# A change to a kernel

A Trainium2 kernel in raw Bass. Each change is traced through the code before it is run; then its result is given, and at the end why.

## The inputs

From the reference program:

~~~python
D_MODEL = 1024
BATCH = 1
SEQ = 256
DEPTH = 2
N_META = 16
EPS = 1e-6
GATE_CLAMP = 1.0 - 1e-6
CONV_DIM = D_MODEL // 2
CONV_K = 31
MLA_HEADS = D_MODEL // 128
Q_RANK = D_MODEL // 4
KV_RANK = D_MODEL // 8
NOPE_DIM = 64
ROPE_DIM = 32
V_DIM = 64
QK_DIM = NOPE_DIM + ROPE_DIM
ROPE_BASE = 10000.0
Q_BLOCK = 128
HGRN_HEADS = D_MODEL // 256
HGRN_DK = 128
HGRN_DV = (D_MODEL // 2) // HGRN_HEADS
HGRN_CHUNK = 64
D_FF = 4 * D_MODEL
N_BRANCH = 3
SPLIT_SIZES = (
    2 * CONV_DIM,
    Q_RANK,
    KV_RANK,
    ROPE_DIM,
    HGRN_HEADS * HGRN_DK,
    HGRN_HEADS * HGRN_DK,
    HGRN_HEADS * HGRN_DV,
    HGRN_HEADS * HGRN_DV,
    N_BRANCH * D_MODEL,
)
SPLIT_POINTS = tuple(int(s) for s in np.cumsum(SPLIT_SIZES)[:-1])
N_IN = int(sum(SPLIT_SIZES))
DEEPNORM_ALPHA = (2.0 * DEPTH) ** 0.25
DEEPNORM_BETA = (8.0 * DEPTH) ** -0.25
LN_EPS = 1e-5
N_ATTN_HEADS = 8
REL_BUCKETS = 32
REL_MAX_DIST = 2048
A_HEADS = 8
A_HEAD_DIM = D_MODEL // 16
A_BLOCK = 128
def setup_inputs(seed=0):
    out = dict(first_inputs(seed))
    for name, value in second_inputs(seed + 1).items():
        if name != "x":
            out[name + "_2"] = value
    return out
def setup_inputs(seed=0):
    import zlib
    import numpy as np
    out = dict(_drawn_inputs(seed))
    spreads = {}
    factors = {'conv_ln_b': 4.386,
     'q_a_norm_g': 3.512,
     'q_norm_g': 3.492,
     'k_norm_g': 3.84,
     'rel_bias_2': 4.632,
     'ab_conv_2': 2.825,
     'ab_head_norm_2': 34.105,
     'c_gate_b_2': 8.0,
     'c_cmp_pos_2': 4.663,
     'moe_br_g_2': 7.07,
     'moe_br_e_2': 26.068}
    for name, (base, spread) in spreads.items():
        noise = np.random.default_rng([zlib.crc32(name.encode()), seed]).standard_normal(out[name].shape)
        drawn = base * np.exp(spread * noise) if base else spread * noise
        out[name] = jnp.asarray(drawn.astype(out[name].dtype))
    for name, factor in factors.items():
        out[name] = (out[name] * factor).astype(out[name].dtype)
    return out
~~~

## The kernel

This version passes the check below. Parts that the changes do not touch are left out, as marked.

~~~python
from contextlib import ExitStack
import numpy as np
import concourse.bass as bass
from concourse import mybir
F32 = mybir.dt.float32
F32R = mybir.dt.float32r
I32 = mybir.dt.int32
ALU = mybir.AluOpType
ACT = mybir.ActivationFunctionType
AX = mybir.AxisListType
D = 1024
KT = D // 128
# ... lines 13 to 17 left out
TP = 288
EPS = 1e-6
CLAMP = 1.0 - 1e-6
CONV_K = 31
HEADS = 8
NOPE, ROPE, QK, VD = 64, 32, 96, 64
H4 = 4
SB, SS = 32, 4
NB = TP // SB
D_FF = 4 * D
FT = D_FF // 128
ALPHA = (2.0 * DEPTH) ** 0.25
LN_EPS = 1e-5
BUCKETS, MAX_DIST = 32, 2048
NCMP = (SEQ - 32) // 16 + 1
NEXP, EH = 16, D // 2
GROUP = NEXP // 4
EXPERT_CHUNKS = 12
GROUP_ROWS = GROUP * EXPERT_CHUNKS * 128
NEG = -1e30
A_SCALE, C_SCALE = 64 ** -0.5, 128 ** -0.5
CHUNK = 1024
RING = 4
ROUTED_RING = 6
SPLIT = 4
FH = FT // 2
def first_column(l):
    return N_META if l == DEPTH - 1 else 0
def feature_chunks(w):
    k, m = w.shape
    return w.reshape(k // 128, 128, m // 128, 128).transpose(2, 1, 0, 3).reshape(m // 128, 128, k)
def grouped(w, n):
    t = feature_chunks(w)
    return t.reshape(t.shape[0] // n, n, 128, -1).transpose(0, 2, 1, 3).reshape(-1, 128, n * t.shape[2])
def token_chunks(w):
    return w.reshape(4, 2, 128, 512).transpose(0, 2, 1, 3).reshape(4, 128, 1024)
def padded(a):
    out = np.zeros((a.shape[0], 128, CHUNK), np.float32)
    out[:, :, : a.shape[2]] = a
    return out
def weight_stream(i):
    out = []
    for l in range(DEPTH):
        w = i["w_in"][l]
        at = np.cumsum([0, 1024, 256, 128, 32, 512, 512, 512, 512, 3072])
        conv, cq, ckv, rope, hq, hf, hi, hg, gate = (w[:, at[j] : at[j + 1]] for j in range(9))
        c = feature_chunks(conv)
        out += [c.reshape(2, 4, 128, 1024).transpose(1, 0, 2, 3).reshape(8, 128, 1024)]
        out += [feature_chunks(hf), feature_chunks(hq), feature_chunks(hg), feature_chunks(hi)]
        out += [feature_chunks(cq), feature_chunks(ckv)]
        r = np.zeros((D, 128), np.float32)
# ... lines 69 to 79 stand in the diff
        for half in range(2):
            out += [f1[FH * half : FH * half + FH], f2[:, :, 2 * half : 2 * half + 2].transpose(0, 2, 1, 3).reshape(-1, 128, 1024)]
    w = i["ab_w_in_2"][0]
    part = lambda j: w[:, 512 * j : 512 * j + 512]
    out += [feature_chunks(part(0)), feature_chunks(part(1)), token_chunks(part(2))]
    out += [feature_chunks(part(3)), feature_chunks(part(4)), token_chunks(part(5)), feature_chunks(part(6))]
    out += [feature_chunks(i["ab_w_out_2"][0])]
    moe = lambda l: experts(i["moe_w_gate_2"][l], i["moe_w_up_2"][l], i["moe_w_down_2"][l])
    out += [moe(0)]
    w = i["c_w_in_2"][0]
    kv = w[:, D : D + 1536].reshape(D, 3, 2, 256)
    out += [feature_chunks(kv[:, 0].reshape(D, 512)), feature_chunks(w[:, :D])]
    out += [feature_chunks(kv[:, 1, 0]), feature_chunks(kv[:, 2, 0])]
    out += [token_chunks(kv[:, 1:, 1].reshape(D, 512))]
    w1 = [i["c_cmp_w1_2"][0, s].reshape(8, 4, 128, 256).transpose(0, 2, 1, 3).reshape(8, 128, 1024) for s in range(2)]
    w2 = padded(i["c_cmp_w2_2"][0].reshape(2, 2, 128, 128).transpose(2, 0, 1, 3).reshape(1, 128, 512))
    out += [w1[0], w1[1][:2], w2, w1[1][2:], w2, feature_chunks(i["c_w_out_2"][0]), moe(1)]
    return np.concatenate(out, axis=0)
def experts(gate, up, down):
    out = []
    for e in range(NEXP):
        out += [token_chunks(gate[e]), token_chunks(up[e]), down[e].reshape(4, 128, 1024)]
    return np.concatenate(out, axis=0)
def layout(widths):
    at, out = 0, {}
    for name, n in widths:
        out[name] = (at, n)
        at += n
    return out, at
PARAMS, NPAR = layout(
    [(f"{n}{l}", c) for l in range(DEPTH) for n, c in (
        ("norm1", 8), ("convw", 4 * CONV_K), ("convb", 4), ("clng", 4), ("clnb", 4), ("qa", 2), ("kva", 1),
        ("qn", 1), ("kn", 1), ("lb", 4), ("hn", 4), ("norm2", 8),
        ("lng0_", 8), ("lnb0_", 8), ("lng1_", 8), ("lnb1_", 8), ("router", KT * 20), ("rbias", 20))]
    + [("ibias", 1), ("fbias", 1), ("abconv", 8 * 4), ("abhead", 4), ("wif", KT * 8),
       ("pos", 64), ("wcg", KT * 24), ("cgbias", 24), ("rel", HEADS)])
CONSTS, NCONST = layout([
    ("ident", 128), ("flip", 128), ("ones", 128), ("causal", 528), ("logcount", 256), ("tri", SB),
    ("cos", T), ("sin", T), ("rank", 4), ("pick", 31), ("eps", 2), ("bucket", 384)])
KEPT = NCONST - 384
def parameters(i):
    out = np.zeros((128, NPAR), np.float32)
    def put(name, a):
        at, n = PARAMS[name]
        a = np.asarray(a, np.float32)
        a = a.reshape(a.shape[0], -1)
        out[: a.shape[0], at : at + n] = a
    col = lambda v: np.asarray(v).reshape(-1, 128).T
    turns = [None, None]
    for l in range(DEPTH):
        put(f"norm1{l}", col(i["norm1_g"][l]))
        put(f"convw{l}", i["conv_w"][l].reshape(CONV_K, 4, 128).transpose(2, 1, 0))
# ... lines 132 to 146 left out
        r = np.concatenate([i["moe_wr_g_2"][l], i["moe_wr_e_2"][l].transpose(1, 0, 2).reshape(D, 16)], axis=1)
        put(f"router{l}", r.reshape(KT, 128, 20).transpose(1, 0, 2))
        put(f"rbias{l}", np.concatenate([i["moe_br_g_2"][l], i["moe_br_e_2"][l].reshape(-1)])[None])
# ... lines 150 to 153 left out
    put("abconv", i["ab_conv_2"][0].reshape(4, 8, 128).transpose(2, 1, 0))
    put("abhead", col(i["ab_head_norm_2"][0]))
    put("wif", i["ab_w_in_2"][0][:, 3584:3592].reshape(KT, 128, 8).transpose(1, 0, 2))
    put("pos", i["c_cmp_pos_2"][0].transpose(2, 0, 1))
    put("wcg", i["c_w_in_2"][0][:, 2560:2584].reshape(KT, 128, 24).transpose(1, 0, 2))
# ... lines 159 to 161 left out
def constants():
    out = np.zeros((128, NCONST), np.float32)
    def put(name, a, row=0):
        at, n = CONSTS[name]
        out[row : row + a.shape[0], at : at + n] = a.reshape(a.shape[0], -1)
    p = np.arange(128)
    put("ident", np.eye(128))
    put("flip", np.eye(128)[::-1])
    put("ones", np.ones((128, 128)))
    put("causal", np.where(np.arange(528)[None] - 256 <= p[:, None], 0.0, NEG))
    d = p[:, None] + 128 - np.arange(256)[None]
    n = ((d <= 128).astype(int) + (d % 4 == 0) + (d % 16 == 0)) * (d >= 0)
    put("logcount", np.where(n > 0, np.log(np.maximum(n, 1)), NEG))
    put("tri", (np.arange(SB)[None] <= (p % SB)[:, None]).astype(float))
    half = ROPE // 2
    inv = 10000.0 ** (-np.arange(half, dtype=np.float32) / np.float32(half))
    ang = (np.arange(T, dtype=np.float32)[None] * inv.astype(np.float32)[:, None]).astype(np.float32)
    put("cos", np.concatenate([np.cos(ang)] * 2), NOPE)
    put("sin", np.concatenate([-np.sin(ang), np.sin(ang)]), NOPE)
    n = np.maximum(255 - np.arange(384), 0)
    exact = BUCKETS // 2
    large = exact + (np.log(np.maximum(n, 1) / exact) / np.log(MAX_DIST / exact) * (BUCKETS - exact)).astype(int)
    put("bucket", (np.where(n < exact, n, np.minimum(large, BUCKETS - 1))[None] == np.arange(BUCKETS)[:, None]).astype(float))
    put("pick", np.tile(np.eye(31)[15], (128, 1)))
    put("eps", np.tile([EPS, LN_EPS], (128, 1)))
    put("rank", np.tile([4.0, 3.0, 2.0, 1.0], (128, 1)))
    return out
class Lane:
    def __init__(self, eng, step):
        self.eng, self.step, self.count = eng, step, {}
    def __call__(self, ins, sem=None):
        sem = sem or self.step
        n = self.count[sem.name] = self.count.get(sem.name, 0) + 1
        ins.then_inc(sem, 1)
        self.eng.wait_ge(sem, n)
class Splits:
    def __init__(self):
        self.chunks, self.marks, self.known = [], {}, ()
        self.first, self.routed = {}, {}
        self.slot, self.turn, self.before, self.last = [], [], [], {}
        self.by_pool = []
    def place(self, routed):
        n = len(self.slot)
        slot = n % RING
        if routed:
            m = len(self.routed) % ROUTED_RING
            slot = m if m >= RING else (len(self.slot) - len(self.routed) + m) % RING
            self.routed[n] = routed
        before = self.last.get(slot)
        self.slot.append(slot)
        self.before.append(before)
        self.turn.append(1 if before is None else self.turn[before] + 1)
# ... lines 214 to 222 stand in the diff
        self.splits, self.split, self.next, self.paused = splits, split, 0, False
        self.ceilings = [splits.first["moe", l, "gate", 0, 0] for l in range(2)] + [len(splits.chunks)]
    def __call__(self, mark):
        while not self.paused and self.next < min(self.splits.limit(mark), self.ceilings[0]):
            self.one()
    def one(self):
        self.split(self.next, self.splits.chunks[self.next])
        self.next += 1
    def to(self, n):
        while self.next < n:
            self.one()
class Banks:
    def __init__(self, psum, full, free):
        self.psum, self.full, self.free = psum, full, free
        self.next, self.uses, self.of, self.held = 0, [0] * 8, {}, set()
    def hold(self, key, bank):
        self.of[key] = (bank, self.uses[bank])
        self.uses[bank] += 1
        self.held.add(bank)
    def take(self, pe, key, bank=None):
        while bank is None and self.next in self.held:
            self.next = (self.next + 1) % 8
        if bank is None:
            bank, self.next = self.next, (self.next + 1) % 8
        n = self.uses[bank]
        self.uses[bank] = n + 1
        assert key not in self.of, key
        self.of[key] = (bank, n)
        if n:
            pe.wait_ge(self.free[bank], n)
        return self.psum[:, bank, :]
    def tile(self, key):
        return self.psum[:, self.of[key][0], :]
    def filled(self, key):
        return self.full[self.of[key][0]]
    def await_(self, eng, key):
        b, n = self.of[key]
        eng.wait_ge(self.full[b], n + 1)
        return self.psum[:, b, :]
    def freed(self, key):
        return self.free[self.of[key][0]]
    def await_read(self, eng, key):
        b, n = self.of[key]
        eng.wait_ge(self.free[b], n + 1)
def build_program(nc, stream, params, consts, x_in, out, scratch):
    n_chunks = stream.shape[0] // 128
    with ExitStack() as ctx:
        def sb(name, *shape, dtype=F32, stack=ctx):
# ... lines 271 to 276 left out
        ring = sb("ring", RING, CHUNK)
        W_HI = sb("W_HI", SPLIT, CHUNK, dtype=F32R)
        W_LO = sb("W_LO", SPLIT, CHUNK, dtype=F32R)
# ... lines 280 to 290 left out
        size = 212000 // 4 - ((RING + 2 * SPLIT) * CHUNK + 5 * KT * T + 8 * TP + NPAR + KEPT + 16 * 256 + 2 * TP + 264 + 120 + 64)
# ... lines 292 to 396 left out
        PC = YAB[:, 0, :].rearrange("p (i h n) -> p i h n", i=2, h=HEADS)
        PCS = YAB[:, 1, :48].rearrange("p (a i h) -> p a i h", a=3, i=2)
# ... lines 399 to 419 left out
        def ring_slot(n):
            s = splits.slot[n]
            return ring[:, s, :] if s < RING else SQ[:, CHUNK * (s - RING) : CHUNK * (s - RING) + CHUNK]
# ... lines 423 to 425 left out
        def _(pe):
            state = {"n": 0, "held": None, "release": []}
            keys = {}
            def filled(done):
                splits.marks[keys.pop(done.name)] = (len(splits.chunks), state["n"])
# ... lines 431 to 449 left out
            def chunk(split=False, routed=None, by_pool=False):
# ... lines 451 to 455 left out
                if split:
                    i = len(splits.chunks)
                    splits.chunks.append(n)
                    splits.by_pool.append(by_pool)
                    pe.wait_ge(split_pool if by_pool else split_lo, splits.by_pool.count(by_pool))
                    return W_HI[:, i % SPLIT, :], W_LO[:, i % SPLIT, :]
# ... lines 462 to 467 left out
            def project(key, x, n=T, chunks=1, ready=None, by_pool=False):
                dst, done = take(*key)
                for c in range(chunks):
                    w = chunk(isinstance(x(0), tuple), by_pool=by_pool)
                    for k in range(KT):
                        last = c == chunks - 1 and k == KT - 1
# ... lines 474 to 476 left out
            def tokens(key, x, tiles):
                dsts = [take(*key, i) for i in range(len(tiles))]
                for c in range(4):
                    w = chunk(isinstance(x(0, 0, 128), tuple))
                    splits.marks[(*key, "chunks")] = (len(splits.chunks), state["n"])
# ... lines 482 to 503 left out
            hn_parts = lambda k: (HN_HI[:, k, :], HN_LO[k])
            def start():
                dst, done = take("bucket_bias")
                mm(dst[:HEADS, :384], PAR[:BUCKETS, PARAMS["rel"][0] : PARAMS["rel"][0] + HEADS], BUCKET[:BUCKETS, :], done=done)
                for l in range(DEPTH):
                    dst, done = take("router_offset", l)
                    mm(dst[:, :20], ones(1, 128), par(f"rbias{l}", 1), True, False)
                    for k in range(KT):
                        shift = par(f"lnb0_{l}")[:, k : k + 1].to_broadcast([128, 128])
                        mm(dst[:, :20], shift, par(f"router{l}")[:, 20 * k : 20 * k + 20], False, k == 7, done if k == 7 else None)
            def till(name, before):
                return lambda k: pe.wait_ge(sem(name), before + k + 1)
            def bias():
                pe.wait_ge(sem("hankel"), 16)
                for g in range(4):
                    dst, done = take("bias", g)
                    mm(dst[:, :], cst("flip"), SQ[:, 512 * g : 512 * g + 512], done=done)
            def norm(r):
                if r == 0:
                    pe.wait_ge(sem("loaded"), 48)
                column_sums(("norm", r), sq, KT, T, till("norm_squares", KT * r))
            def conv_in(l):
                banks.hold(("conv_sum", l), 7)
                project(("conv_a", l, 0), lambda k: WEIGHTED[:, k, :], ready=till("weighted", KT * 2 * l))
                project(("conv_g", l, 0), hn, ready=till("normed", KT * 2 * l))
                for j in range(1, 4):
                    project(("conv_a", l, j), hn_parts, ready=till("hn_split", KT * l) if j == 1 else None, by_pool=True)
                    project(("conv_g", l, j), hn_parts, by_pool=True)
            def hgrn_in(l):
                for name in ("hf", "hq", "hg", "hi"):
                    for j in range(4):
                        project((name, l, j), hn_parts, by_pool=True)
            def hgrn_rows(l):
                for j in range(4):
                    banks.await_read(pe, ("hi", l, j))
                for i, (lo, n) in enumerate(TOK1):
                    dst, done = take("hi_rows", l, i)
                    for j in range(4):
                        turn(dst[:n, 128 * j : 128 * j + 128], HB[:, j, lo : lo + n], 128, done if j == 3 else None)
            def mla_in(l):
                for j in range(2):
                    project(("cq", l, j), hn_parts, by_pool=True)
                project(("ckv", l), hn_parts, by_pool=True)
                project(("rope", l), hn_parts, by_pool=True)
            def conv_norm(l):
                banks.held.clear()
                column_sums(("conv_mean", l), lambda k: CO[:, k, :], 4, T, lambda k: pe.wait_ge(sem(f"conv_out{k}"), l + 1))
            def conv_var(l):
                pe.wait_ge(sem("conv_squares"), l + 1)
# ... lines 553 to 559 stand in the diff
            def branch_out(l, b, c):
                src, name = ((CO, "conv_done"), (HO, "hgrn_done"), (OT, None))[b]
                ready = till(name, 4 * l) if name else lambda k: banks.await_read(pe, ("pv", l, k))
                at = first_column(l)
                half_projects(("branch", l, b), lambda k: src[:, k, at:T], T - at, (c,), None if c else ready)
            def hgrn_block(l, i):
                pe.wait_ge(sem("decayed"), NB * l + i + 1)
                d = HD[i % 3]
                qq = d[:, 0:1024].rearrange("p (j h t) -> p j h t", j=8, h=4)
                dst, done = take("scores", l, i)
                for h in range(4):
                    row = dst[SB * h : SB * h + SB, :]
                    if i:
                        mm(row[:, : SB * i], qq[:, 0, h, :], d[:, 1024 + SB * i * h : 1024 + SB * i * (h + 1)])
                    for j in range(8):
                        lo = SB * i + SS * j
                        mm(row[:, lo : lo + SS], qq[:, j, h, :], HKK[:, h, lo : lo + SS], done=done if (h, j) == (3, 7) else None)
            def hgrn_turn(l, i):
                banks.await_read(pe, ("scores", l, i))
                dst, done = take("turned", l, i)
                n = -(-SB * (i + 1) // 128)
                for s in range(n):
                    turn(dst[:, 128 * s : 128 * s + 128], HA[i % 2][:, 128 * s : 128 * s + 128], 128, done if s == n - 1 else None)
            def hgrn_values(l):
                banks.await_read(pe, ("turned", l, NB - 1))
                banks.await_read(pe, ("hi_rows", l, 2))
                for h in range(4):
                    dst, done = take("ho", l, h)
                    for s, (lo, k) in enumerate(TOK1):
                        mm(dst[:, lo:TP], HV[:k, s, 128 * h : 128 * h + 128], HAT[:k, s, h, lo:TP], s == 0, s == 2, done if s == 2 else None)
            def row_sums(key, x, rows, heads, lo=0, hi=None):
                if lo == 0:
                    take(*key)
                dst, done = banks.tile(key), banks.filled(key)
                for h in range(lo, heads if hi is None else hi):
                    mm(dst[:heads, :T], cst("pick", 15 - h, heads, rows), x(h), h == 0, h == heads - 1, done if h == heads - 1 else None)
            def spread(key, row, rows, heads, roots):
                dst, done = take(*key)
                mm(dst[:rows, :T], ident(heads)[:, row : row + 1].to_broadcast([heads, rows]), roots[:heads, :T], done=done)
            def hgrn_norm(l):
                pe.wait_ge(sem("hgrn_squares"), l + 1)
                row_sums(("hgrn_var", l), sq, 128, 4)
            def hgrn_spread(l):
                pe.wait_ge(sem("row_roots"), 3 * l + 1)
                for h in range(4):
                    spread(("hgrn_root", l, h), h, 128, 4, HR)
            def mla_norm(l):
                pe.wait_ge(sem("latent_squares"), 2 * l + 1)
                column_sums(("cq_var", l), lambda k: sq(4 + k), 2, T)
                pe.wait_ge(sem("latent_squares"), 2 * l + 2)
                column_sums(("ckv_var", l), lambda k: sq(6), 1, T)
            def mla_q(l):
# ... lines 612 to 620 left out
            def mla_kv(l):
# ... lines 622 to 629 left out
            def head_sums(l, which, lo):
                if lo == 0:
                    pe.wait_ge(sem("head_squares"), 2 * l + which + 1)
# ... lines 633 to 676 left out
            def ff2(l, half):
                at = first_column(l)
                for m in range(KT):
                    project(("ff2", l, half, m), lambda k: (F1_HI[l][:, k, :], F1_LO[l][:, k, :]), T - at, chunks=2,
# ... lines 681 to 719 left out
            def turn_probs(key, ready, count, p):
                pe.wait_ge(sem(ready), count)
# ... lines 722 to 782 left out
            def router_rows(l):
# ... lines 784 to 792 left out
                pe.wait_ge(sem("before"), l + 1)
# ... lines 794 to 813 left out
            def expert_chunk(l, part, e, c):
                splits.first["moe", l, part, e, c] = splits.first["moe", l, "last"] = len(splits.chunks)
# ... lines 816 to 906 left out
            def moe_lead(l):
                splits.marks["moe", l, "start"] = (len(splits.chunks), state["n"])
# ... lines 909 to 1003 left out
            for name, *args in SCHEDULE:
                if name in steps:
                    steps[name](*args)
                splits.marks["step", name, *args] = (len(splits.chunks), state["n"])
            splits.known = frozenset(splits.chunks)
# ... lines 1009 to 1016 left out
        def _(act):
            lane = Lane(act, sem("scalar_step"))
            def split(s, n):
                act.wait_ge(arrived[splits.slot[n]], 16 * splits.turn[n])
                if s >= SPLIT:
                    act.wait_ge(split_used, s - SPLIT + 1)
                lane(nc.scalar.activation(W_HI[:, s % SPLIT, :], ring_slot(n), ACT.Copy), split_hi)
            follow = Follower(splits, split)
            def fn(dst, src, f, sem_=None, **kw):
                lane(nc.scalar.activation(dst, src, f, **kw), sem_)
            def fn_free(dst, src, f, key, **kw):
                nc.scalar.activation(dst, src, f, **kw).then_inc(banks.freed(key), 1)
                banks.await_read(act, key)
                follow(key)
# ... lines 1031 to 1034 left out
            def root(key, dst, n, count, rows=128, eps=0):
                evacuate(key, dst, n, ACT.Sqrt, rows, scale=1.0 / count, bias=cst("eps", eps, 1, rows))
# ... lines 1037 to 1069 left out
            def conv_in(l):
                for j in range(4):
                    wait_bank("conv_a", l, j)
                    follow(("conv_a", l, j))
# ... lines 1074 to 1126 left out
            def hgrn_args(l, i):
                act.wait_ge(sem("clamped_args"), NB * l + i + 1)
                n = 1024 + 4 * SB * i
                fn(HD[i % 3][:, :n], HD[i % 3][:, :n], ACT.Exp, sem("decay_exps"))
            def hgrn_turn(l, i):
# ... lines 1132 to 1134 left out
            def hgrn_values(l):
# ... lines 1136 to 1139 left out
            def hgrn_norm(l):
# ... lines 1141 to 1144 left out
            def mla_q(l):
                for h in range(HEADS):
                    evacuate(("q", l, h), QH[:QK, h, :], rows=QK)
            def mla_kv(l):
# ... lines 1149 to 1152 left out
            def head_squares(l, which):
# ... lines 1154 to 1156 left out
                fn(SQ[:QK, : HEADS * T], src, ACT.Square, sem("head_squares"))
            def key_rows(l):
# ... lines 1159 to 1188 left out
            def ff2(l, half):
                for m in range(KT):
                    wait_bank("ff2", l, half, m)
                    follow(("ff2", l, half, m))
# ... lines 1193 to 1206 left out
            def y_chunks():
                follow.paused = False
                follow.to(splits.marks["step", "y_out", 0][0] - (KT - 1) + 2)
# ... lines 1210 to 1228 left out
            def turned(key, dst, before):
                src = wait_bank(*key)
                if before is not None:
                    wait_bank(*before)
# ... lines 1233 to 1237 left out
            def b_scores(h):
                if h == 0:
                    follow.paused = True
# ... lines 1241 to 1277 left out
            def abreast(l, *step):
                follow.to(min(splits.marks["step", step[0], l, *step[1:]][0] + SPLIT - 1, splits.first["moe", l, "last"] + 1))
            def moe_lead(l):
                first = lambda part, e, c=0: splits.first["moe", l, part, e, c]
                ahead = SPLIT - 1
                follow.to(first("gate", 0) + 2)
                x_tok_high(l, 0)
                follow.to(first("gate", 0) + 3)
                x_tok_high(l, 1)
                follow.to(first("gate", 0) + 5)
# ... lines 1288 to 1293 left out
                follow.to(first("up", 0) + ahead)
                for q in range(2):
                    evacuate(("moe", l, "gate", 0, q), SGM[:, 2 * q : 2 * q + 2, :], 512, ACT.Silu)
                for k in range(KT):
                    follow.to(first("up" if k < 4 else "gate", k // 4, k % 4) + 1 + ahead)
# ... lines 1299 to 1332 left out
            def moe_done(l):
                follow.to(splits.first["moe", l, "last"] + 1)
                follow.ceilings.pop(0)
            def c_in():
# ... lines 1337 to 1342 left out
                follow(("c_v", "chunks"))
# ... lines 1344 to 1381 left out
            def c_turn_windows(h):
                before = ("c_pv", h - 2) if h >= 2 else None
                for b in range(2):
                    turned(("c_turned", h, b), PT[2 * (h % 2) + b], before)
            def c_values(h):
                fn(X_HI[:, h, :], wait_bank("c_pv", h)[:, :256], ACT.Copy, sem("c_high"))
                follow(("c_pv", h))
            steps = locals()
            for name, *args in SCHEDULE:
                follow.paused = name in ("blocks", "compress", "c_gelu", "c_hidden", "c_blocks", "c_windows", "c_compressed", "c_compressed_norm", "c_compressed_turn")
                if name in steps:
                    steps[name](*args)
                follow(("step", name, *args))
        @block.vector
        def _(dve):
            lane = Lane(dve, sem("vector_step"))
            def split(s, n):
# ... lines 1399 to 1401 left out
                lane(nc.vector.tensor_tensor(W_LO[:, s % SPLIT, :], ring_slot(n), W_HI[:, s % SPLIT, :].bitcast(F32), ALU.subtract), split_lo)
            follow = Follower(splits, split)
# ... lines 1404 to 1414 left out
            def free(ins, *key):
                ins.then_inc(banks.freed(key), 1)
                banks.await_read(dve, key)
                follow(key)
# ... lines 1419 to 1421 left out
            def mean(key, dst, n, count):
                src = wait_bank(*key)
                free(nc.vector.tensor_scalar(dst, src[:, :n], 1.0 / count, None, ALU.mult), *key)
# ... lines 1425 to 1458 left out
            def bias():
                for g in range(4):
                    src = wait_bank("bias", g)[:, :].rearrange("p (h c) -> p h c", h=2)
                    mask = bc(cst("causal", 128, 256)[:, None, :], [128, 2, 256])
                    count = bc(cst("logcount")[:, None, :], [128, 2, 256])
                    tt(BIAS_C[:, 2 * g : 2 * g + 2, :], src, mask, ALU.add)
                    free(nc.vector.tensor_tensor(BIAS_A[:, 2 * g : 2 * g + 2, :], src, count, ALU.add), "bias", g)
# ... lines 1466 to 1567 left out
            def hgrn_clamp(l, i):
                dve.wait_ge(sem("decay_args"), NB * l + i + 1)
                ts(HD[i % 3][:, :1024], HD[i % 3][:, :1024], 0.0, None, ALU.min, done=sem("clamped_args"))
            def hgrn_args(l, i):
                dve.wait_ge(sem("decay_exps"), NB * l + i + 1)
# ... lines 1573 to 1580 left out
            def hgrn_block(l, i):
# ... lines 1582 to 1588 left out
            def hgrn_norm(l):
# ... lines 1590 to 1607 left out
            def hgrn_values(l):
# ... lines 1609 to 1614 left out
            def turn_queries(l):
# ... lines 1616 to 1619 left out
            def turned_queries(l):
                r = slice(NOPE, QK)
                dve.wait_ge(sem("head_squares"), 2 * l + 1)
# ... lines 1623 to 1669 left out
            def ff1(l, half):
                for m in range(FH * half, FH * half + FH):
                    follow(("ff1", l, m))
# ... lines 1673 to 1732 left out
            def b_scores(h):
                if h == 0:
                    follow.paused = True
# ... lines 1736 to 1756 left out
            def y_chunks():
                follow.paused = False
                follow.to(splits.marks["step", "y_out", 0][0] - (KT - 1) + 2)
# ... lines 1760 to 1788 left out
            def layer_norm(r):
# ... lines 1790 to 1797 left out
                ts(BEF[:, :], cst("causal", 256, 128), 0.0, None, ALU.is_lt, done=sem("before"))
# ... lines 1799 to 1811 left out
            def first_of(dst, x, top, scratch_, done=None):
                s4 = [128, 2, 4]
                tt(scratch_, x, bc(top, s4), ALU.is_equal)
# ... lines 1815 to 1929 left out
            def abreast(l, *step):
                follow.to(min(splits.marks["step", step[0], l, *step[1:]][0] + SPLIT - 1, splits.first["moe", l, "last"] + 1))
            def moe_lead(l):
                first = lambda part, e, c=0: splits.first["moe", l, part, e, c]
                ahead = SPLIT - 1
                x_low(l, range(2))
                follow.to(first("gate", 0) + 1)
                x_low(l, range(2, 4))
                follow.to(first("gate", 0) + 2)
                x_low(l, range(4, KT))
                follow.to(first("gate", 0) + 3)
                x_tok_low(l, 0)
                follow.to(first("gate", 0) + 4)
                x_tok_low(l, 1)
                follow.to(first("gate", 0) + 5)
                expert_weights(l)
                for k in range(KT):
                    if k == 4:
                        follow.to(first("gate", 1) + ahead)
                        banks.await_read(dve, ("gate_rows", l, 1))
                        wide_hidden(l, 0, 0)
                        follow.to(first("gate", 1) + 1 + ahead)
                        wide_hidden(l, 0, 1)
                    follow.to(first("up" if k < 4 else "gate", k // 4, k % 4) + 1 + ahead)
# ... lines 1954 to 1958 left out
            def moe_done(l):
                follow.to(splits.first["moe", l, "last"] + 1)
# ... lines 1961 to 1965 left out
                follow.ceilings.pop(0)
# ... lines 1967 to 2002 left out
            def c_compressed():
# ... lines 2004 to 2012 left out
                p, top = PC[:, :, :, :15], PCS[:, 0, :, :]
                lane(nc.vector.tensor_reduce(top, p, AX.X, ALU.max))
                ts(top, top, NEG / 10, None, ALU.max)
                tt(p, p, bc(top[:, :, :, None], [128, 2, HEADS, 15]), ALU.subtract, sem("compressed_centered"))
# ... lines 2017 to 2039 left out
                    n = 128 * i + 128
                    p = PAIRS[h % 3][:, :, i, :n]
                    tt(p, p, bc(SM[:, s + 2 + i : s + 6 : 2][:, :, None], [128, 2, n]), ALU.mult, sem("c_probs") if i else None)
            steps = locals()
            for name, *args in SCHEDULE:
                follow.paused = name in ("blocks", "compress", "c_gelu", "c_hidden", "c_blocks", "c_windows", "c_compressed", "c_compressed_norm", "c_compressed_turn")
                if name in steps:
                    steps[name](*args)
                follow(("step", name, *args))
        @block.gpsimd
        def _(pool):
            lane = Lane(pool, sem("gpsimd_step"))
            def split(s, n):
                if not splits.by_pool[s]:
                    return
                pool.wait_ge(split_hi, s + 1)
                lane(nc.gpsimd.tensor_tensor(W_LO[:, s % SPLIT, :], ring_slot(n), W_HI[:, s % SPLIT, :].bitcast(F32), ALU.subtract), split_pool)
            follow = Follower(splits, split)
            def start():
                for l in range(DEPTH):
                    banks.await_(pool, ("router_offset", l))
                    for k in range(KT):
                        w = par(f"router{l}")[:, 20 * k : 20 * k + 20]
                        lane(nc.gpsimd.tensor_scalar(w, w, par(f"lng0_{l}")[:, k : k + 1], None, ALU.mult), sem("router_scaled") if k == 7 else None)
            def hgrn_args(l, i):
                pool.wait_ge(sem("summed"), l + 1)
                if i >= 3:
                    banks.await_(pool, ("scores", l, i - 3))
                d, lo = HD[i % 3], SB * i
                qq = d[:, :1024].rearrange("p (j h t) -> p j h t", j=8, h=4)
                shape = [128, 8, 4, SB]
                b = HB[:, :, lo : lo + SB]
                ref = b.rearrange("p h (j f) -> p j h f", f=SS)[:, :, :, 0:1]
                lane(nc.gpsimd.tensor_tensor(qq, bc(b[:, None, :, :], shape), bc(ref, shape), ALU.subtract), None if i else sem("decay_args"))
                if i:
                    kk = d[:, 1024 : 1024 + 4 * lo].rearrange("p (h s) -> p h s", h=4)
                    lane(nc.gpsimd.tensor_tensor(kk, bc(HB[:, :, lo : lo + 1], [128, 4, lo]), HB[:, :, :lo], ALU.subtract), sem("decay_args"))
            def ff1(l, half):
                for m in range(FH * half, FH * half + FH):
                    banks.await_read(pool, ("ff1", l, m))
                    x = F1[l][:, m % 4, :]
                    if m == 0:
                        pool.wait_ge(sem("normed"), KT * (2 * l + 1) + 1)
                        lane(nc.gpsimd.tensor_tensor(x, x, RS[:, first_column(l) : T], ALU.mult))
                    lane(nc.gpsimd.tensor_tensor(x, x, x, ALU.mult), sem("squared"))
            def ab_in():
                banks.await_(pool, ("aq", 0))
                lane(nc.gpsimd.memset(BIN[:, :, 0:3], 0.0), sem("b_padding"))
            steps = locals()
# ... lines 2089 to 2094 stand in the diff
            sp.dma_start(XT[:, :, :], x_in).then_inc(sem("x_loaded"), 16)
            sp.dma_start(CST[:, :], consts[:, :KEPT]).then_inc(sem("loaded"), 16)
            sp.dma_start(BUCKET, consts[:, KEPT:]).then_inc(sem("loaded"), 16)
            sp.dma_start(PAR[:, :], params).then_inc(sem("loaded"), 16)
            def load(n, row):
                sp.dma_start(ring_slot(n), stream[bass.ds(row, 128), :]).then_inc(arrived[splits.slot[n]], 16)
            maker = {n: split_pool if by_pool else split_lo for n, by_pool in zip(splits.chunks, splits.by_pool)}
            rank, counts = [], {}
            for n in range(n_chunks):
                freed = maker.get(n, w_used)
                counts[freed.name] = counts.get(freed.name, 0) + 1
                rank.append((freed, counts[freed.name]))
            group_at, begin = {}, {}
            for n in range(n_chunks):
                if splits.before[n] is not None:
                    sp.wait_ge(*rank[splits.before[n]])
                if n not in splits.routed:
                    load(n, 128 * n)
                    continue
                l, g, c = splits.routed[n]
                if l not in begin:
                    begin[l] = 128 * n
                    sp.wait_ge(sem("order"), l + 1)
                if (l, g) not in group_at:
                    group_at[l, g] = sp.value_load(ORD[0:1, g : g + 1], min_val=0, max_val=3 * GROUP_ROWS)
                load(n, group_at[l, g] + (begin[l] + 128 * c))
            for k in range(KT):
                sp.wait_ge(sem("ln_done"), KT * 3 + k + 1)
                sp.dma_start(out[:, k, :], HT[:, k, :]).then_inc(sem("stored"), 16)
            sp.wait_ge(sem("stored"), 16 * KT)
def experts_order(l):
    row = lambda part, e: [("rows_down" if part == "down" else "rows", l, *(() if part == "down" else (part,)), e, c) for c in range(4)]
    wide = lambda part, e: [("wide", l, part, e, c) for c in range(4)]
    down = lambda e: [("wide_down", l, e, c) for c in range(4)]
    hidden = lambda e: [("hidden", l, e, q) for q in range(2)]
    s = [("moe_lead", l)] + row("gate", GROUP) + row("up", GROUP) + wide("up", 1) + [("rows_turn", l, GROUP)]
    pending = hidden(1)
    for e in range(GROUP + 1, NEXP):
        s += row("gate", e)
        if e < 3 * GROUP:
            n = e - GROUP - 1
            between = (wide("gate", 2) + wide("up", 2) + wide("gate", 3) + wide("up", 3))[(16 * n) // 6 : (16 * n + 16) // 6]
        else:
            n = 4 * (e - 3 * GROUP)
            between = (down(0) + down(1) + down(2) + down(3))[n - n // 8 : n + 4 - (n + 4) // 8]
        s += between[:1] + pending[:1] + row("up", e)[:2] + between[1:2] + row("up", e)[2:]
        s += row("down", e - 1)[:1] + pending[1:] + between[2:3] + row("down", e - 1)[1:] + between[3:]
        s += [("rows_turn", l, e)]
        pending = [h for u in (2, 3) if ("wide", l, "up", u, 3) in between for h in hidden(u)]
        if e > 3 * GROUP and e < 3 * GROUP + 3:
            s += [("scatter", l, e - 3 * GROUP - 1)]
    return s + down(3)[2:3] + row("down", NEXP - 1) + down(3)[3:] + [("scatter", l, 2), ("moe_done", l)]
def schedule():
    s = [("bound_args",), ("norm", 0), ("start",)]
    for l in range(DEPTH):
        s += [("norm", 2 * l)] if l else []
        s += [("conv_in", l), ("conv_taps", l)] + ([] if l else [("bounds",), ("store_bias",)])
        s += [("hgrn_in", l), ("mla_in", l), ("hgrn_scaled", l), ("hgrn_rows", l), ("hgrn_log", l)]
        s += [("conv_norm", l), ("hgrn_sum", l), ("mla_norm", l), ("gate", l, 0, 0), ("conv_var", l), ("hgrn_strip", l), ("first_gate", l)]
        s += [("gate", l, 0, m) for m in range(1, 5)] + [("conv_silu", l)] + [("gate", l, 0, m) for m in range(5, KT)] + [("hgrn_clamp", l, 0), ("hgrn_clamp", l, 1), ("hgrn_args", l, 0)]
# ... lines 2155 to 2163 stand in the diff
        s += [("query_roots", l), ("gate", l, 2, 5), ("key_spread", l, 4)]
        s += [("att_scores", l, 0), ("att_scores", l, 1), ("gate", l, 2, 6), ("gate", l, 2, 7)]
        for h in range(HEADS):
            s += [("att_norm", l, h)]
            s += [("att_scores", l, h + 2)] if h + 2 < HEADS else []
            s += [("att_turn", l, h)]
            s += [("branch_out", l, 1, h // 2)] if h % 2 else []
            s += [("att_values", l, h // 2)] if h % 2 else []
        s += [("branch_out", l, 2, c) for c in range(4)] + [("mix_out", l), ("norm", 2 * l + 1)]
        s += [("hankel",)] if l == DEPTH - 1 else []
        s += [("ff1", l, 0)]
        s += [("bias",)] if l == DEPTH - 1 else []
        s += [("ff2", l, 0), ("ff1", l, 1), ("ff2", l, 1)]
    s += [("split_x", -1), ("ab_in",), ("a_scores", 0)]
    for h in range(HEADS):
        s += [("a_scores", h + 1)] if h + 1 < HEADS else []
        s += [("bqk_in", h), ("a_norm", h), ("a_turn", h)]
        s += [("b_taps", h - 1)] if h else []
        s += [("a_values", h // 2)] if h % 2 else []
    s += [("b_taps", HEADS - 1), ("if_in",), ("b_conv",), ("b_gates",), ("bv_in",), ("gate_rows",), ("b_scores", 0), ("bo_in", 0)]
    for h in range(H4 - 1):
        s += [("b_norm_weights", h), ("b_scores", h + 1), ("bo_in", h + 1), ("b_turn", h)]
        s += [("bo_gates",)] if h == H4 - 2 else []
        s += [("b_values", h)]
    s += [("b_norm_weights", H4 - 1), ("b_mean", 0), ("b_turn", H4 - 1), ("y_chunks",), ("b_var", 0), ("b_root", 0), ("split_a",), ("b_recip", 0)]
    s += [("b_values", H4 - 1), ("b_mean", 1), ("b_scale", 0), ("b_var", 1), ("b_root", 1), ("b_recip", 1), ("b_scale", 1)]
    for l in range(2):
        if l:
            press = lambda s_, *at: [("compress", s_, c) for c in at]
            s += [("split_x", 1), ("c_in",), ("blocks", 0), ("blocks", 1), ("c_windows", 0), ("c_windows", 1)] + press(0, 0, 1, 2)
            s += [("c_norm_windows", 0), ("c_norm_windows", 1)] + press(0, 3) + [("c_windows", 2)] + press(0, 4, 5, 6, 7) + [("c_norm_windows", 2), ("c_gelu", 0)]
            s += press(1, 0) + [("c_hidden", 0)] + press(1, 1) + [("c_blocks", 0)] + press(1, 2) + [("c_compressed",)] + press(1, 3)
            s += [("c_turn_windows", 0)] + press(1, 4) + [("c_turn_windows", 1)] + press(1, 5, 6) + [("c_compressed_norm",)] + press(1, 7)
            s += [("c_gelu", 1), ("c_windows", 3), ("c_hidden", 1), ("c_compressed_turn",), ("c_blocks", 1)]
            for h in range(HEADS):
                later = [h + 2] if 2 <= h < HEADS - 2 else []
                s += ([("c_norm_windows", h)] if h >= 3 else []) + [("c_products", j) for j in later]
                s += ([("c_turn_windows", h)] if h >= 2 else []) + ([("c_split", h - 1)] if h else [])
                s += [("c_scores", j) for j in later] + [("c_values", h)]
            s += [("c_split", HEADS - 1)]
        s += [("y_out", l), ("layer_norm", 2 * l), ("router", l), ("order", l)] + experts_order(l)
        s += [("layer_norm", 2 * l + 1)]
    return s
def kernel(**inputs):
    from concourse import bacc, mybir as _mybir
    from concourse.bass_utils import run_bass_kernel_spmd
    i = {k: np.asarray(v) for k, v in inputs.items()}
    tokens = np.concatenate([i["meta"], i["x"][0]], axis=0)
    arrays = {
        "weights": np.ascontiguousarray(weight_stream(i).reshape(-1, CHUNK)),
        "params": parameters(i),
        "consts": constants(),
        "x": np.ascontiguousarray(tokens.T.reshape(KT, 128, T).transpose(1, 0, 2)),
# ... lines 2217 to 2224 left out
    return np.ascontiguousarray(y.transpose(2, 1, 0).reshape(1, SEQ, D))
~~~

## The check

Each version is built for the chip and then run in the instruction-level simulator with its race detector on. The run must end, and the outputs must be finite and agree with the reference within bounds. A version can fail by a data race, a semaphore race, a deadlock, NaN or inf, wrong values, a read of memory that it has not written, or a refusal by the build. The simulator fills memory that was never written with NaN and refuses most reads of bytes that still belong to an earlier tile. The race detector takes semaphore waits and drains, with what follows from them, as order. Queue order serves between TensorE's matmuls and transposes, except in the row-tile case below; on another engine it does not order a compute instruction's write after an earlier compute instruction's read, whatever the distance. It also counts as data races, when nothing orders them, two engines on one PSUM bank and 32-partition quadrant, reads included; two matmuls from different row tiles of one tiling mode into one bank and quadrant; and two Pool instructions in which different Q7 cores both read or both write the same 16 partitions, the cores being counted from each operand's start partition. A wait on an engine's compute instruction covers its earlier compute instructions. Most reads of SBUF or PSUM bytes last written under another tensor's name are refused, padding included.

## Change 1, to the kernel above

~~~diff
--- before.py
+++ after.py
@@ -69,11 +69,11 @@
         r[:, NOPE:QK] = rope
         out += [feature_chunks(r)]
         gates = [feature_chunks(gate[:, g * D : (g + 1) * D]) for g in range(3)]
-        out += [gates[0], grouped(i["w_conv_out"][l], 2), gates[2]]
+        out += [gates[0], grouped(i["w_conv_out"][l], 2), gates[2][:7]]
         uq = i["w_uq"][l].reshape(2, 128, HEADS, QK).transpose(2, 1, 0, 3)
         out += [padded(uq.reshape(2, 4, 128, 2 * QK).transpose(0, 2, 1, 3).reshape(2, 128, 8 * QK))]
         ukv = i["w_ukv"][l].reshape(128, HEADS, 2, 64).transpose(0, 2, 1, 3)
-        out += [ukv.reshape(1, 128, 1024)]
+        out += [gates[2][7:], ukv.reshape(1, 128, 1024)]
         out += [gates[1], grouped(i["w_hgrn_out"][l], 2), grouped(i["w_attn_out"][l], 2)]
         out += [feature_chunks(i["w_out"][l])]
         f1, f2 = feature_chunks(i["w_ff1"][l]), feature_chunks(i["w_ff2"][l]).reshape(KT, 128, 4, 1024)
@@ -214,9 +214,12 @@
         self.last[slot] = n
     def limit(self, mark):
         begun, n = self.marks[mark]
-        count = min(begun - 1 + SPLIT, len(self.chunks))
-        while count and self.chunks[count - 1] > n - 2 + RING and self.before[self.chunks[count - 1]] not in self.known:
-            count -= 1
+        count, top = min(begun, begun - 1 + SPLIT), min(begun - 1 + SPLIT, len(self.chunks))
+        reach = n - 2 + RING
+        while reach + 1 < len(self.before) and reach < n + 2 * RING and self.before[reach + 1] in self.known:
+            reach += 1
+        while count < top and self.chunks[count] <= reach:
+            count += 1
         return count
 class Follower:
     def __init__(self, splits, split):
@@ -553,7 +556,7 @@
                 column_sums(("conv_var", l), sq, 4, T)
             def gate(l, b, m):
                 at = first_column(l)
-                if b == 1:
+                if b == 1 and m < 5:
                     project(("gate", l, b, m), lambda k: HN[:, k, at:], T - at)
                 else:
                     project(("gate", l, b, m), lambda k: (HN_HI[:, k, at:], HN_LO[k][:, at:]), T - at, by_pool=True)
@@ -2089,6 +2092,8 @@
             for name, *args in SCHEDULE:
                 if name in steps:
                     steps[name](*args)
+                if name in ("hgrn_args", "hgrn_clamp"):
+                    follow.paused = args[1] < NB - 1
                 follow(("step", name, *args))
         @block.sync
         def _(sp):
@@ -2155,9 +2160,9 @@
         s += [("branch_out", l, 0, c) for c in range(4)]
         for i in range(NB):
             s += [("hgrn_args", l, i + 1)] if i + 1 < NB else []
-            s += [("hgrn_block", l, i)] + ([("gate", l, 1, i)] if i < KT else []) + [("hgrn_turn", l, i)]
+            s += [("hgrn_block", l, i)] + ([("gate", l, 1, i)] if i < 5 else []) + [("hgrn_turn", l, i)]
             s += [("hgrn_clamp", l, i + 2)] if i + 2 < NB else []
-        s += [("hgrn_values", l), ("mla_q", l), ("hgrn_norm", l), ("turn_queries", l), ("mla_kv", l), ("head_squares", l, 0), ("key_rows", l)]
+        s += [("gate", l, 1, 5), ("hgrn_values", l), ("gate", l, 1, 6), ("mla_q", l), ("hgrn_norm", l), ("turn_queries", l), ("gate", l, 1, 7), ("mla_kv", l), ("head_squares", l, 0), ("key_rows", l)]
         s += [("hgrn_spread", l), ("turned_queries", l), ("gate", l, 2, 0), ("hgrn_gates", l), ("head_sums", l, 0, 0), ("gate", l, 2, 1)]
         s += [("head_sums", l, 0, 4), ("head_squares", l, 1), ("turned_key_rows", l), ("gate", l, 2, 2), ("head_sums", l, 1, 0)]
         s += [("gate", l, 2, 3), ("head_sums", l, 1, 4), ("head_roots", l), ("head_recips", l), ("gate", l, 2, 4), ("key_spread", l, 0)]
~~~

### Trace

1. The hunks in order.
 - `weight_stream`: the eighth chunk of `gates[2]` moves behind the two `uq` chunks and in front of `ukv`. The total is unchanged.
 - `Splits.limit`: the lookahead of all Followers is computed upward from `begun`, with a contiguous `reach`.
 - PE `gate`: branch 1 with m of 5, 6, 7 takes the split path (HN_HI, HN_LO, W_HI, W_LO, `split_pool`) instead of HN.
 - Pool step loop: `follow.paused` is set after each `hgrn_args` or `hgrn_clamp`.
 - `schedule`: gates (1,5), (1,6), (1,7) leave the block loop. They go before `hgrn_values`, before `mla_q` and before `mla_kv`. PSUM banks rotate in the new order.

2. Does the stream order match the consumption order? NB = 288/32 = 9. Let P be the first chunk of `gates[2]`. The loop uses P..P+4 for i = 0..4, then gate 5 uses P+5 and gate 6 uses P+6. `mla_q` uses its two `uq` chunks P+7 and P+8, gate 7 uses P+9, and `mla_kv` uses P+10. The stream is `gates[2][:7]` (P..P+6), uq (P+7, P+8), `gates[2][7:]` (P+9), ukv (P+10). Between `mla_q` and gate 7 stand `hgrn_norm` and `turn_queries`; the first is a row sum of squares against "pick", and the second, by its name, only turns queries. Neither owned a stream section before. `feature_chunks` of a 1024 x 1024 weight gives (8,128,1024), so both slices are legal in `np.concatenate`. The orders agree.

3. Are HN_HI and HN_LO still whole at gates (1,5..7)? The same operands `(HN_HI[:, k, at:], HN_LO[k][:, at:])` serve gate b=0 before and gate b=2, m=0..7 after these points. Nothing could overwrite them in between without breaking b=2. The free size is T - at, 272 or 256, with the same shapes. The three new users fall inside a proven lifetime. HN itself now ends earlier, at gate (1,4), and an earlier end cannot make a later overwriter race.

4. The new `limit`, compared with the old one. Old: start at `min(begun+3, len)` and drop while the last chunk is above n+2 and its predecessor is not in `known`. New: start at `begun`, and rise while `chunks[count] <= reach`. `reach` starts at n+2 and grows only over chunks whose `before` is in `known`. Every chunk admitted is at most n+2 or has a known predecessor, so the new count never exceeds the old one. The floor `begun` was the old floor too, since split chunks already begun are at most n-1. `min(begun, begun+3)` is just `begun`. `before[reach+1]` is guarded by `reach + 1 < len`, and None is not in the frozenset.

5. Can less lookahead starve a wait? ACT's `conv_in` waits for ("conv_a", l, j) before it follows, so lookahead is needed there. Trip j=0, layer 0: mark (0, 1), reach 3, chunks[0]=2 and [1]=3 admitted. That is conv_a 1 and conv_g 1, what PE needs next. Trip j=1: mark (1, 3), reach at least 5, top 4, so chunks 2..5 are admitted; conv_a 2 is chunk 4. Trip j=3: mark (5, 7), top 8, reach at least 9, so the next chunks 8..10 come in. For `ff2` with two chunks each, the next pair is n and n+1, inside n+2. In a run of purely split chunks, top = begun+3 ends at chunk n+2, so the two formulas agree. They differ only where an unsplit chunk lies between, and there a step mark after each schedule entry raises n. For `tokens` the mark (*key, "chunks") is overwritten to the last chunk, and the floor `begun` covers it. The moe parts use `follow.to`. Bodies left out there keep this from being complete.

6. Does Pool's pause withhold a split that PE needs? The last step before the pause is ("gate", l, 0, 7), whose mark floor is everything begun, so gate 0's chunks are all split by Pool. Then clamp 0 pauses. Steps until the resume: clamp 1, args 0, `branch_out` b=0 on `src[:, k, at:T]`, a plain tensor rather than a tuple, the hgrn blocks with their args, turns and clamps, and gates (1,0..4) on HN, also plain. None of them waits on `split_pool`. The body of `half_projects` is left out. The resume: in trip i=6, args 7 leaves it paused (7 < 8) and clamp 8 gives 8 < 8, False. args 8 in trip 7 is False as well. The loop adds no clamp after i=6. Layer 1 repeats this, and `ff1` meets paused = False.

7. What does Pool do at the clamp 8 mark? n = P+5 and reach = P+7; P+8 follows P+4, which is unsplit, so it stops. Admitted are P+5 and P+6. Pool waits `split_hi` for both before `hgrn_args` 8. Has ACT issued them without needing args 8? At gate (1,2), n = P+3 and reach = P+5, so ACT splits P+5. At gate (1,3), reach = P+6, so it splits P+6. Their loads wait for P+1 and P+2, both unsplit and counted by `w_used`, used by PE in gates 1 and 2. Those ACT entries precede its exp 8, so no cycle arises. W_HI reuse waits `split_used` for gate (0,4..7) chunks, long consumed.

8. Next, the chain after the blocks. At gate (1,5) n = P+6 and reach is P+8. P+9 follows P+5 and P+10 follows P+6, both known; P+11 follows P+7 and stops it if `uq` is plain (the `mla_q` body is left out; if split it would be known). ACT may take P+9. Its load stands behind P+7 and P+8, whose slots were freed by P+3 and P+4, and behind Pool's split of P+5, already issued at clamp 8. Pool takes P+9 at the same step mark. Its W slot is that of index b-2, with b the index of P+5, a branch 0 gate. The first of the next gates, P+11, is index b+3 and waits for b-1, also done. The old formula could skip over a plain chunk whose user came later; the contiguous rule closes that here.

9. `maker` in the sync block is built from `splits.by_pool`, so P+5, P+6 and P+9 are freed by `split_pool` and no longer by `w_used`. PE waits `split_pool` at the count of by_pool chunks so far. Pool waits `split_hi` s+1 first, so ACT's ring read is complete before the slot is reloaded. On PE, whether `w_used` is skipped for split chunks rests in the same `chunk` code as for branch 0.

10. Banks: `take` rotates over 8 with waits on `free`, and every engine but sync walks the same SCHEDULE, so gate 5 is evacuated before `ho`, gate 6 before `q`, and gate 7 before the kv banks. Keys are unchanged and unique. Could an evacuator wait for ("gate", l, 1, 7) before its new place, for instance in `hgrn_values` or `mla_q`? ACT's `mla_q` prints only the evacuations. DVE's `hgrn_values` and ACT's gate body are left out, so this stays open. The consumer `hgrn_gates` comes after `mla_kv`, later than gate 7. The values of gates (1,5..7) now have the split precision used by the gates of branches 0 and 2.

11. Weighing. No printed line yields a failure. What could break is a deadlock from an unseen wait or from the shorter lookahead in omitted moe steps, with a race on an unseen gate destination behind it. The riskiest new access is Pool's split of P+5 and P+6 between clamp 8 and args 8; it is closed by `pool.wait_ge(split_hi, s + 1)` with ACT's splits issued at gates (1,2) and (1,3). The forecast is a pass.

Verdict before the run: it passes the check (chance of passing: 83 in 100).

### Result

The version passed the check.

## Why change 1 passed

A near version deadlocked:

~~~text
DeadlockException: Deadlock detected!
simulate(): machine quiescent with 7 timeline(s) still parked — deadlock:
  Core 0: ACT waits for SP, SP waits for PE, PE waits for DVE, DVE waits for PL, PL waits for ACT.
  Core 0: ACT is stuck at I-15513 (EventSemaphore, just before kernel.py:1023): weights_arrived1 (Sem117) is 176 and must be >= 192. SP I-27067 (DMACopy, kernel.py:2100) would add 16, but comes 2 instructions after I-27063, where SP is stuck; 142 more instructions would add to it.
[cut]
~~~

From that version to this one:

~~~diff
--- before.py
+++ after.py
@@ -70,9 +70,9 @@
         out += [feature_chunks(r)]
         gates = [feature_chunks(gate[:, g * D : (g + 1) * D]) for g in range(3)]
-        out += [gates[0], grouped(i["w_conv_out"][l], 2), gates[2]]
+        out += [gates[0], grouped(i["w_conv_out"][l], 2), gates[2][:7]]
         uq = i["w_uq"][l].reshape(2, 128, HEADS, QK).transpose(2, 1, 0, 3)
         out += [padded(uq.reshape(2, 4, 128, 2 * QK).transpose(0, 2, 1, 3).reshape(2, 128, 8 * QK))]
         ukv = i["w_ukv"][l].reshape(128, HEADS, 2, 64).transpose(0, 2, 1, 3)
-        out += [ukv.reshape(1, 128, 1024)]
+        out += [gates[2][7:], ukv.reshape(1, 128, 1024)]
         out += [gates[1], grouped(i["w_hgrn_out"][l], 2), grouped(i["w_attn_out"][l], 2)]
         out += [feature_chunks(i["w_out"][l])]
@@ -215,7 +215,10 @@
     def limit(self, mark):
         begun, n = self.marks[mark]
-        count = min(begun - 1 + SPLIT, len(self.chunks))
-        while count and self.chunks[count - 1] > n - 2 + RING and self.before[self.chunks[count - 1]] not in self.known:
-            count -= 1
+        count, top = min(begun, begun - 1 + SPLIT), min(begun - 1 + SPLIT, len(self.chunks))
+        reach = n - 2 + RING
+        while reach + 1 < len(self.before) and reach < n + 2 * RING and self.before[reach + 1] in self.known:
+            reach += 1
+        while count < top and self.chunks[count] <= reach:
+            count += 1
         return count
 class Follower:
@@ -2090,4 +2093,6 @@
                 if name in steps:
                     steps[name](*args)
+                if name in ("hgrn_args", "hgrn_clamp"):
+                    follow.paused = args[1] < NB - 1
                 follow(("step", name, *args))
         @block.sync
~~~

The weak place is the lookahead of ACT and Pool at the mark of `("gate", l, 0, 7)`, before the hgrn blocks. Let P be the first `gates[2]` chunk and b the index of split chunk P+5. The mark holds begun b and n = P-4; the next split chunks are P+5, P+6 and P+9.

The near version's `limit` began at b+3 and tested only the last one. P+9 follows P+5 in its slot, P+5 is in `known`, so the loop stopped and P+5 and P+6 came in too. Their loads follow plain P+1 and P+2, used by PE in gates (1,1) and (1,2). ACT would then wait for the load of P+5 before its hgrn exps, and Pool on `split_hi` before `hgrn_args`. ACT lacks the load, SP the PE use, PE `decayed`, DVE `decay_args`: the message's cycle. The message's numbers name the chunk: in layer 0, P is 8 + 16 + 4 + 8 + 4 = 40, and `weights_arrived1` at 192 = 16 * 12 is the twelfth load of slot 1, chunk 45 = P+5.

Now `while reach + 1 < len(self.before) ...` stops at P-1, because `before[P]` is plain P-4, and `self.chunks[count] <= reach` keeps P+5 out. The rule comes from the code. In the kernel before the change, gates (1,5..7) were plain; assuming plain `uq` and `ukv` (bodies left out), the next split chunks P+11..P+13 followed plain chunks and were dropped. The pause starts after this mark, so alone it would not help (not run).

On a chip. No chip run of this version is shown, and a pass in the simulator leaves that open.

The trace in hindsight. The forecast was right. Steps 4 and 8 decided it: every admitted chunk must lie within a contiguous reach, and "The old formula could skip over a plain chunk whose user came later". Step 6 looked at the critical mark, ("gate", l, 0, 7), but gave only its floor; the reach there is P-1, which excludes P+5.

Step 5 is false at j=3: "the next chunks 8..10 come in". Begun is 5 and top is 8, so indices 5..7 come in, which are chunks 7..9.

Steps 7 and 8 recount correctly. The result settles the doubts left in steps 5, 6 and 10 about the omitted moe, `half_projects` and evacuation bodies, as far as the simulator goes. Step 8 also rested on the omitted `mla_q` body, step 9 on `chunk`.

To carry over. When some chunks of a shared in-order load ring move from plain to split use, compute the lookahead at the last mark before the plain run, and test the slot predecessor of every chunk in a contiguous reach up to the last one admitted, the plain chunks in between included, not just the last one's.
